# Interleaving the two heads of a pair in the attention score and value matmuls on the tensor engine

A Trainium2 kernel in raw Bass, reviewed for correctness before it was run.

## The reference

~~~python
import math
import jax, jax.numpy as jnp
from jax import lax
import numpy as np
D_MODEL = 1024
BATCH = 1
SEQ = 512
DEPTH = 2
CHUNK = 64
N_A_LAYERS = DEPTH // 2
N_B_LAYERS = DEPTH - N_A_LAYERS
SSM_GROUP = 16
SSM_GROUPS = D_MODEL // SSM_GROUP
SSM_STATE = 64
N_HEADS = 16
HEAD_DIM = D_MODEL // N_HEADS
Q_BLOCK = 128
PEER_HEADS = 8
PEER_NKEYS = 128
PEER_EXPERTS = PEER_NKEYS * PEER_NKEYS
PEER_TOPK = 16
PEER_QDIM = 256
PEER_TOK_BLOCK = 128
PLE_DIM = 256
ALPHA = (2 * DEPTH) ** 0.25
BETA = (8 * DEPTH) ** -0.25
LN_EPS = 1e-5
kernel_name = "yoco_s5_stickbreak_peer_trunk"
def layer_norm(h, g, b):
    hf = h.astype(jnp.float32)
    mu = jnp.mean(hf, axis=-1, keepdims=True)
    var = jnp.mean(jnp.square(hf - mu), axis=-1, keepdims=True)
    y = (hf - mu) * lax.rsqrt(var + LN_EPS)
    return (y * g.astype(jnp.float32) + b.astype(jnp.float32)).astype(h.dtype)
def s5_mixer(h, w_in, lam_re, lam_im, log_dt, b_re, b_im, c_re, c_im, d_skip, w_glu):
    bsz, seq, _ = h.shape
    f32 = jnp.float32
    u = (h @ w_in).astype(f32)
    ug = u.reshape(bsz, seq, SSM_GROUPS, SSM_GROUP)
    lam = lax.complex(lam_re.astype(f32), lam_im.astype(f32))
    dt = jnp.exp(log_dt.astype(f32))[:, None]
    a_bar = jnp.exp(lam * dt)
    b_cplx = lax.complex(b_re.astype(f32), b_im.astype(f32))
    b_bar = ((a_bar - 1.0) / lam)[..., None] * b_cplx
    bu = lax.complex(jnp.einsum('bsgc,gpc->bsgp', ug, jnp.real(b_bar)),
                     jnp.einsum('bsgc,gpc->bsgp', ug, jnp.imag(b_bar)))
    a_seq = jnp.broadcast_to(a_bar[None, None], (1, seq, SSM_GROUPS, SSM_STATE))
    def combine(left, right):
        a_l, b_l = left
        a_r, b_r = right
        return a_l * a_r, a_r * b_l + b_r
    _, states = lax.associative_scan(combine, (a_seq, bu), axis=1)
    y = (jnp.einsum('bsgp,gcp->bsgc', jnp.real(states), c_re.astype(f32))
         - jnp.einsum('bsgp,gcp->bsgc', jnp.imag(states), c_im.astype(f32)))
    y = y.reshape(bsz, seq, D_MODEL) + d_skip.astype(f32) * u
    y = jax.nn.gelu(y).astype(h.dtype)
    val, gate = jnp.split(y @ w_glu, 2, axis=-1)
    return val * jax.nn.sigmoid(gate)
def shared_kv(h, g, b, w_kv):
    bsz, seq, _ = h.shape
    k, v = jnp.split(layer_norm(h, g, b) @ w_kv, 2, axis=-1)
    return (k.reshape(bsz, seq, N_HEADS, HEAD_DIM), v.reshape(bsz, seq, N_HEADS, HEAD_DIM))
def stick_breaking_mixer(h, w_q, w_o, k, v):
    bsz, seq, _ = h.shape
    q = (h @ w_q).reshape(bsz, seq, N_HEADS, HEAD_DIM)
    scale = HEAD_DIM ** -0.5
    outs = []
    for blk in range(seq // Q_BLOCK):
        t0 = blk * Q_BLOCK
        t1 = t0 + Q_BLOCK
        qb, kb, vb = q[:, t0:t1], k[:, :t1], v[:, :t1]
        z = jnp.einsum('bqhd,bkhd->bhqk', qb, kb).astype(jnp.float32) * scale
        mask = jnp.arange(t1)[None, :] < jnp.arange(t0, t1)[:, None]
        log_keep = jnp.where(mask, jax.nn.log_sigmoid(-z), 0.0)
        later = lax.cumsum(log_keep, axis=3, reverse=True) - log_keep
        w = jnp.where(mask, jnp.exp(jax.nn.log_sigmoid(z) + later), 0.0)
        outs.append(jnp.einsum('bhqk,bkhd->bqhd', w.astype(vb.dtype), vb))
    o = jnp.concatenate(outs, axis=1).reshape(bsz, seq, D_MODEL)
    return o @ w_o
def peer_ffn(h, w_q, k1, k2, u_tab, v_tab):
    bsz, seq, _ = h.shape
    n_tok = bsz * seq
    xt = h.reshape(n_tok, D_MODEL)
    q = (xt @ w_q).reshape(n_tok, PEER_HEADS, PEER_QDIM).astype(jnp.float32)
    q1, q2 = jnp.split(q, 2, axis=-1)
    s1 = jnp.einsum('thd,nd->thn', q1, k1.astype(jnp.float32))
    s2 = jnp.einsum('thd,nd->thn', q2, k2.astype(jnp.float32))
    v1, i1 = lax.top_k(s1, PEER_TOPK)
    v2, i2 = lax.top_k(s2, PEER_TOPK)
    cand = (v1[..., :, None] + v2[..., None, :]).reshape(n_tok, PEER_HEADS, PEER_TOPK * PEER_TOPK)
    sc, ci = lax.top_k(cand, PEER_TOPK)
    e1 = jnp.take_along_axis(i1, ci // PEER_TOPK, axis=-1)
    e2 = jnp.take_along_axis(i2, ci % PEER_TOPK, axis=-1)
    idx = e1 * PEER_NKEYS + e2
    gates = jax.nn.softmax(sc, axis=-1)
    n_blk = n_tok // PEER_TOK_BLOCK
    def block(args):
        xb, ib, gb = args
        act = jnp.einsum('td,thkd->thk', xb, u_tab[ib]).astype(jnp.float32)
        wgt = (gb * jax.nn.gelu(act)).astype(xb.dtype)
        return jnp.einsum('thk,thkd->td', wgt, v_tab[ib])
    out = lax.map(block, (xt.reshape(n_blk, PEER_TOK_BLOCK, D_MODEL),
                          idx.reshape(n_blk, PEER_TOK_BLOCK, PEER_HEADS, PEER_TOPK),
                          gates.reshape(n_blk, PEER_TOK_BLOCK, PEER_HEADS, PEER_TOPK)))
    return out.reshape(bsz, seq, D_MODEL).astype(h.dtype)
def setup_inputs(seed: int = 0) -> dict:
    key = jax.random.key(seed)
    ks = jax.random.split(key, 32)
    f32 = jnp.float32
    def nrm(k, shape, std):
        return std * jax.random.normal(k, shape, f32)
    D, G, P = D_MODEL, SSM_GROUPS, SSM_STATE
    x = nrm(ks[0], (BATCH, SEQ, D), 1.0)
    p = nrm(ks[1], (DEPTH, BATCH, SEQ, PLE_DIM), 1.0)
    ln_mix_g = 1.0 + nrm(ks[2], (DEPTH, D), 0.02)
    ln_mix_b = nrm(ks[3], (DEPTH, D), 0.02)
    ln_ffn_g = 1.0 + nrm(ks[4], (DEPTH, D), 0.02)
    ln_ffn_b = nrm(ks[5], (DEPTH, D), 0.02)
    ssm_w_in = nrm(ks[6], (N_A_LAYERS, D, D), D ** -0.5)
    ssm_lam_re = -0.5 * jnp.exp(nrm(ks[7], (N_A_LAYERS, G, P), 0.01))
    ssm_lam_im = math.pi * jnp.arange(P, dtype=f32)[None, None, :] + nrm(ks[8], (N_A_LAYERS, G, P), 0.01)
    ssm_log_dt = jax.random.uniform(ks[9], (N_A_LAYERS, G), f32, math.log(1e-3), math.log(1e-1))
    ssm_b_re = nrm(ks[10], (N_A_LAYERS, G, P, SSM_GROUP), (2 * SSM_GROUP) ** -0.5)
    ssm_b_im = nrm(ks[11], (N_A_LAYERS, G, P, SSM_GROUP), (2 * SSM_GROUP) ** -0.5)
    ssm_c_re = nrm(ks[12], (N_A_LAYERS, G, SSM_GROUP, P), P ** -0.5)
    ssm_c_im = nrm(ks[13], (N_A_LAYERS, G, SSM_GROUP, P), P ** -0.5)
    ssm_d = nrm(ks[14], (N_A_LAYERS, D), 1.0)
    ssm_w_glu = jnp.concatenate([nrm(ks[15], (N_A_LAYERS, D, D), BETA * D ** -0.5),
                                 nrm(ks[16], (N_A_LAYERS, D, D), D ** -0.5)], axis=-1)
    kv_ln_g = 1.0 + nrm(ks[17], (D,), 0.02)
    kv_ln_b = nrm(ks[18], (D,), 0.02)
    w_kv = jnp.concatenate([nrm(ks[19], (D, D), D ** -0.5),
                            nrm(ks[20], (D, D), BETA * D ** -0.5)], axis=-1)
    sb_w_q = nrm(ks[21], (N_B_LAYERS, D, D), D ** -0.5)
    sb_w_o = nrm(ks[22], (N_B_LAYERS, D, D), BETA * D ** -0.5)
    peer_w_q = nrm(ks[23], (DEPTH, D, PEER_HEADS * PEER_QDIM), D ** -0.5)
    peer_k1 = nrm(ks[24], (DEPTH, PEER_NKEYS, PEER_QDIM // 2), (PEER_QDIM // 2) ** -0.5)
    peer_k2 = nrm(ks[25], (DEPTH, PEER_NKEYS, PEER_QDIM // 2), (PEER_QDIM // 2) ** -0.5)
    peer_u = nrm(ks[26], (DEPTH, PEER_EXPERTS, D), D ** -0.5)
    peer_v = nrm(ks[27], (DEPTH, PEER_EXPERTS, D), BETA)
    ple_w = nrm(ks[28], (DEPTH, PLE_DIM, D), PLE_DIM ** -0.5)
    ple_gate = nrm(ks[29], (DEPTH, D, D), D ** -0.5)
    return {"x": x, "p": p, "ln_mix_g": ln_mix_g, "ln_mix_b": ln_mix_b,
            "ln_ffn_g": ln_ffn_g, "ln_ffn_b": ln_ffn_b, "ssm_w_in": ssm_w_in,
            "ssm_lam_re": ssm_lam_re, "ssm_lam_im": ssm_lam_im, "ssm_log_dt": ssm_log_dt,
            "ssm_b_re": ssm_b_re, "ssm_b_im": ssm_b_im, "ssm_c_re": ssm_c_re,
            "ssm_c_im": ssm_c_im, "ssm_d": ssm_d, "ssm_w_glu": ssm_w_glu,
            "kv_ln_g": kv_ln_g, "kv_ln_b": kv_ln_b, "w_kv": w_kv,
            "sb_w_q": sb_w_q, "sb_w_o": sb_w_o, "peer_w_q": peer_w_q,
            "peer_k1": peer_k1, "peer_k2": peer_k2, "peer_u": peer_u, "peer_v": peer_v,
            "ple_w": ple_w, "ple_gate": ple_gate}
def reference(x, p, ln_mix_g, ln_mix_b, ln_ffn_g, ln_ffn_b, ssm_w_in, ssm_lam_re, ssm_lam_im,
              ssm_log_dt, ssm_b_re, ssm_b_im, ssm_c_re, ssm_c_im, ssm_d, ssm_w_glu,
              kv_ln_g, kv_ln_b, w_kv, sb_w_q, sb_w_o, peer_w_q, peer_k1, peer_k2,
              peer_u, peer_v, ple_w, ple_gate):
    h = x
    k_sh = None
    v_sh = None
    for i in range(DEPTH):
        if i < N_A_LAYERS:
            mix = s5_mixer(h, ssm_w_in[i], ssm_lam_re[i], ssm_lam_im[i], ssm_log_dt[i],
                           ssm_b_re[i], ssm_b_im[i], ssm_c_re[i], ssm_c_im[i],
                           ssm_d[i], ssm_w_glu[i])
        else:
            if i == N_A_LAYERS:
                k_sh, v_sh = shared_kv(h, kv_ln_g, kv_ln_b, w_kv)
            j = i - N_A_LAYERS
            mix = stick_breaking_mixer(h, sb_w_q[j], sb_w_o[j], k_sh, v_sh)
        h = layer_norm(ALPHA * h + mix, ln_mix_g[i], ln_mix_b[i])
        ffn = peer_ffn(h, peer_w_q[i], peer_k1[i], peer_k2[i], peer_u[i], peer_v[i])
        h = layer_norm(ALPHA * h + ffn, ln_ffn_g[i], ln_ffn_b[i])
        h = h + jax.nn.sigmoid(h @ ple_gate[i]) * (p[i] @ ple_w[i])
    return h
_drawn_inputs = setup_inputs
def setup_inputs(seed=0):
    import zlib
    import numpy as np
    out = dict(_drawn_inputs(seed))
    spreads = {}
    factors = {'ssm_lam_re': 8.0, 'kv_ln_g': 6.69, 'kv_ln_b': 6.206}
    for name, (base, spread) in spreads.items():
        noise = np.random.default_rng([zlib.crc32(name.encode()), seed]).standard_normal(out[name].shape)
        drawn = base * np.exp(spread * noise) if base else spread * noise
        out[name] = __import__('jax').numpy.asarray(drawn.astype(out[name].dtype))
    for name, factor in factors.items():
        out[name] = (out[name] * factor).astype(out[name].dtype)
    return out
~~~

## The kernel before

This version passed the check below.

Parts that the change does not touch are left out, as marked.

~~~python
import math
from contextlib import ExitStack, contextmanager
import numpy as np
import concourse.bass as bass
from concourse import mybir
ALU = mybir.AluOpType
ACT = mybir.ActivationFunctionType
AX_X = mybir.AxisListType.X
F32 = mybir.dt.float32
U32 = mybir.dt.uint32
P = 128
D = 1024
T = 512
DEPTH = 2
KC = D // P
TB = T // P
HALF = 512
CHB = 4
GROUP = 16
PAIRS = D // (2 * GROUP)
SEG = 256
LEVELS = 8
HEADS = 16
HD = D // HEADS
PH = 8
NKEYS = 128
EXPERTS = NKEYS * NKEYS
TOPK = 16
SLOTS = PH * TOPK
RING = 8
TURN = 2 * RING
V_BEHIND = 4
PLE = 256
ALPHA = (2 * DEPTH) ** 0.25
LN_EPS = 1e-5
LOWEST = -3.0e38
MASKED = -1.0e30
ARENA = 36900
WSLOTS = 2
ROUND = 1.5 * 2.0 ** 23
TWO_PI_HI = 6.28125
TWO_PI_LO = 2 * math.pi - TWO_PI_HI
PI_BELOW = 3.1415925
HB = TB // 2
TH = T // 2
GROUPS = SLOTS // 4
# ... lines 47 to 64 left out
def build(nc, a, out):
    ctx = ExitStack()
    with ctx:
        def sb(name, cols, dt=F32):
            return ctx.enter_context(nc.sbuf_tensor(name, [P, cols], dt))
        def sem(name):
            return ctx.enter_context(nc.semaphore(name))
        ps = ctx.enter_context(nc.psum_tensor("ps", [P, 8, HALF], F32))
        def bank(n):
            return ps[:, n, :]
        h = sb("h", TB * D)
        wring = sb("wring", WSLOTS * KC * HALF)
# ... lines 77 to 136 left out
        KV_AT = here[0]
        KT = place(KC * T)
        V = place(TB * D)
        sgm = [arena[:, here[0] + HALF * q:here[0] + HALF * (q + 1)] for q in range(2)]
        QT = place(KC * TH)
        hTh = place(KC * TH)
        glu_w = [[arena[:, o + g * KC * HALF:o + (g + 1) * KC * HALF] for g in range(2)] for o in (RING * D, KV_AT)]
        dyn = here[0]
        q_sb = [place(TH, dyn if n == 0 else None) for n in range(4)]
        val = [place(HB * TOPK) for _ in range(2)]
        key = [place(HB * SLOTS) for _ in range(2)]
# ... lines 148 to 158 left out
        plw = place(2 * D, dyn)
        pTs = place(2 * TH)
        sgp = [place(HALF) for _ in range(2)]
        hk = place(HB * D, dyn)
        hkT = place(KC * TH)
        ZW = [384, 896]
        ez = [place(ZW[1], dyn if e == 0 else None) for e in range(2)]
        sp_ = [place(ZW[1]) for _ in range(2)]
        def first_q(hf, kb):
            return max(kb - HB * hf, 0) * P
        def strip_at(hf, kb):
            return kb * TH if hf == 0 or kb < 3 else 3 * TH
        def hk_blocks(hf):
            return range(HB * (hf + 1))
        s = {n: sem(n) for n in (
# ... lines 174 to 177 left out
            "scores_full", "scores_read", "gap_set", "gap_exp", "idx_set", "routed", "u_used", "v_used", "diag_set",
            "ffn_full", "ffn_read", "z_full", "z_exp", "soft_set", "sum_full", "weights_set", "o_full", "o_copied")}
        u_in = [sem(f"u_in{r}") for r in range(RING)]
        v_in = [sem(f"v_in{r}") for r in range(RING)]
# ... lines 182 to 188 left out
        W = {"glu": [piece(a["w_glu"], g * D) for g in range(2)]}
# ... lines 190 to 200 left out
        H = {}
# ... lines 202 to 211 left out
        LN_LOADS = [("ln_mix", 0)] + 2 * [("ln_ffn", 0), ("kv", 0), ("ln_mix", 1)] + [("ln_ffn", 1)]
        TILE = {}
        FREE_AT = {}
        NORM, TURN_OVER, PRODUCTS = HB, HB, 2 * HB
        ATTENTION = 3 * HEADS // 2 + 1
        STEPS_ROUTE = 2 * (PH + 1) + 2 * HB + 2
        STEPS_PLE = NORM + TURN_OVER + PRODUCTS
        STEPS_PLE_BLOCK = 1 + 1 + 2
        STEPS_FIRST = [TURN_OVER + STEPS_ROUTE, NORM + TURN_OVER + STEPS_ROUTE]
        STEPS_BETWEEN = STEPS_PLE + NORM + 2 * TURN_OVER + 3 * PRODUCTS + ATTENTION + PRODUCTS + NORM + TURN_OVER + STEPS_ROUTE
# ... lines 222 to 241 left out
        SIDE = [(n0, HB + tb) for n0 in range(2) for tb in range(HB)]
        SIDE_STEPS = {HB + 2 * ((1, 4, 8)[p - 1] + g) + 1: (p, g) for p in range(1, len(SIDE)) for g in range(2)}
        @block.tensor
        def _(pe):
# ... lines 246 to 253 left out
                    i = pe.matmul(bank(6 + q), win[q][:, k * P:(k + 1) * P], xT[:, k * T:(k + 1) * T], start=(k == 0), stop=(k == KC - 1))
                if k1 == KC:
                    i.then_inc(s["u_full"], 1)
            def turn_b(b, q):
                pe.wait_ge(s["u_copied"], b + 1)
                pe.wait_ge(s["bbar_set"], b * 7 + 7)
                for r in range(4):
                    i = pe.transpose(ps[:, 6 + q, r * P:(r + 1) * P], bbd[q][r], ident[:, :])
                i.then_inc(s["bt_full"], 1)
            def bu_of(b, q, j, pair):
                rows = slice(32 * j, 32 * j + 32)
                if j == 0:
                    pe.wait_ge(s["bt_copied"], 4 * b + 4)
                if not (isinstance(pair, int) and pair < 2):
                    pe.wait_ge(s["bu_read"], pair - 1)
                for r in range(2):
                    for g in range(2):
                        i = pe.matmul(ps[:, 2 * (j % 2) + r, g * SEG:(g + 1) * SEG], bT[q][2 * g + r][rows, :],
                                      ub[q][rows, g * SEG:(g + 1) * SEG], start=True, stop=True)
                i.then_inc(s["bu_full"], 1)
            def y_of(b, q, j):
                rows = slice(32 * j, 32 * j + 32)
                if j == 0:
                    if not first(b):
                        pe.wait_ge(s["y_taken"], b)
                    pe.matmul(bank(4 + q), dgD[q], ub[q], start=True, stop=False, skip_group_check=True)
                    pe.wait_ge(s["c_turned"], b * 2 + 2)
                pe.wait_ge(s["prods_set"], b * CHB + (j + 1))
                for k in range(4):
                    for g in range(2):
                        i = pe.matmul(ps[rows, 4 + q, g * SEG:(g + 1) * SEG], cbd[q][2 * g + k // 2][:, 32 * j:32 * j + 32],
                                      prod[j % 2][k][:, g * SEG:(g + 1) * SEG], start=False, stop=(k == 3), skip_group_check=True)
                i.then_inc(s["pair_done"], 1)
            def main(b, q, turn=None, last=False):
                for j in range(CHB):
                    if j < CHB - 2:
                        bu_of(b, q, j + 2, b * CHB + (j + 2))
                    elif not last:
                        bu_of(b + 1, 1 - q, j - 2, b * CHB + (j + 2))
                    if turn is not None and j < 2:
                        feed(b + 1, 1 - q, turn, j * KC // 2, (j + 1) * KC // 2)
                        if j == 1:
                            turn_b(b + 1, 1 - q)
                    y_of(b, q, j)
            for b in range(2):
                feed(b, b, 0, 0, KC)
                turn_b(b, b)
            for j in range(2):
                bu_of(0, 0, j, j)
            main(0, 0)
            with pe.Fori(0, KC // 2 - 1) as it:
                main(2 * it + 1, 1, it + 1)
                main(2 * it + 2, 0, it + 1)
            main(KC - 1, 1, last=True)
            def tile(key):
                t = TILE[key] = len(TILE)
                if t >= 4:
                    pe.wait_ge(s["lin_free"], t - 3)
                return bank(t % 4)
            def linear(key, mats, cols=HALF):
                o = tile(key)[:, 0:cols]
                for k, (lhs, rhs) in enumerate(mats):
                    i = pe.matmul(o, lhs, rhs, start=(k == 0), stop=(k == len(mats) - 1))
                i.then_inc(s["lin_full"], 1)
            def rows(key, src, width, at, n):
                linear(key, [(src[:, k * width + at:k * width + at + P], w_at(n % WSLOTS, k)) for k in range(KC)])
            def columns(key, src, m, n):
                linear(key, [(w_at(n % WSLOTS, k, m * P, (m + 1) * P), src[:, k * TH:(k + 1) * TH]) for k in range(KC)], TH)
            def have(n):
                pe.wait_ge(s[f"w_in{n % WSLOTS}"], 16 * (n // WSLOTS + 1))
            def used(n):
                FREE_AT[n] = len(TILE)
            def copied():
                pe.wait_ge(s["lin_free"], len(TILE))
            def turn_over(what, hf, src, base, tbs=None):
                for tb in tbs or range(HB * hf, HB * hf + HB):
                    pe.wait_ge(s["h_set"], H[what + (tb,)])
                    for q in range(2):
                        b = tile(("turn", what, tb, q))
                        for k in range(4):
                            o = (tb - base) * D + (4 * q + k) * P
                            i = pe.transpose(b[:, k * P:(k + 1) * P], src[:, o:o + P], ident[:, :])
                        i.then_inc(s["lin_full"], 1)
                    yield
            def column_steps(what, hf, src):
                copied()
                for n0 in range(2):
                    n = W[what, hf][n0]
                    have(n)
                    for m in range(4):
                        columns((what, hf, n0, m), src, m, n)
                        if m == 3:
                            used(n)
                        if m % 2:
                            yield
            def row_steps(what, hf, src):
                copied()
                for n0 in range(2):
                    n = W[what, hf][n0]
                    have(n)
                    for tb in range(HB):
                        rows((what, hf, n0, tb), src, TH, tb * P, n)
                        if tb == HB - 1:
                            used(n)
                        yield
            def route(l, hf):
                copied()
                for hh in range(PH + 1):
                    if hh < PH:
                        n = W["pq", l, hf][hh // 2]
                        have(n)
                        columns(("pq", l, hf, hh, 0), hTh, 2 * (hh % 2), n)
                    yield
                    if hh < PH:
                        columns(("pq", l, hf, hh, 1), hTh, 2 * (hh % 2) + 1, n)
                        if hh % 2:
                            used(n)
                    if hh > 0:
                        g = hh - 1
                        seq = (2 * l + hf) * PH + g
                        pe.wait_ge(s["lin_free"], TILE["pq", l, hf, g, 1] + 1)
                        pe.wait_ge(s["k_in"], 32 * (l + 1))
                        if seq >= 2:
                            pe.wait_ge(s["scores_read"], seq - 1)
                        for sd in range(2):
                            for tb in range(HB):
                                c = (sd * HB + tb) * P
                                i = pe.matmul(ps[:, 4 + g % 2, c:c + P], q_sb[2 * (g % 2) + sd][:, tb * P:(tb + 1) * P],
                                              k12s[:, sd * NKEYS:(sd + 1) * NKEYS], start=True, stop=True)
                        i.then_inc(s["scores_full"], 1)
                    yield
                for _ in range(2 * HB + 2):
                    yield
            def ple(l, hf):
                for _ in range(HB):
                    yield
                yield from turn_over(("ffn", l), hf, h, 0)
                copied()
                pe.wait_ge(s["ple_in"], 32 * (2 * l + hf + 1))
                for n0 in range(2):
                    n = W["pg", l, hf][n0]
                    have(n)
                    for tb in range(HB):
                        rows(("pg", l, hf, n0, tb), hTh, TH, tb * P, n)
                        linear(("pw", l, hf, n0, tb), [(pTs[:, k * TH + tb * P:k * TH + (tb + 1) * P],
                                                        plw[:, k * D + n0 * HALF:k * D + (n0 + 1) * HALF]) for k in range(2)])
                        if tb == HB - 1:
                            used(n)
                        yield
            def ple_block(l, tb):
                yield
                yield from turn_over(("ffn", l), 1, h, 0, [tb])
                copied()
                pe.wait_ge(s["ple_in"], 32 * (2 * l + 2))
                for n0 in range(2):
                    n = W["pg", l, 1][n0]
                    have(n)
                    rows(("pg", l, 1, n0, tb), hTh, TH, (tb - HB) * P, n)
                    linear(("pw", l, 1, n0, tb), [(pTs[:, k * TH + (tb - HB) * P:k * TH + (tb - HB + 1) * P],
                                                   plw[:, k * D + n0 * HALF:k * D + (n0 + 1) * HALF]) for k in range(2)])
                    yield
            def strip(hf, hd, kb, c0=0, c1=None):
                w = TH - first_q(hf, kb)
                o = strip_at(hf, kb) + c0
                return ps[:, 2 * (hd % 2) + o // HALF, :][:, o % HALF:o % HALF + (w if c1 is None else c1) - c0]
            def scores(hf, hd):
                rw = slice(64 * (hd % 2), 64 * (hd % 2) + 64)
                c = hd // 2
                if hf * HEADS + hd >= 2:
                    pe.wait_ge(s["weights_set"], hf * HEADS + hd - 1)
                for kb in hk_blocks(hf):
                    i = pe.matmul(strip(hf, hd, kb), KT[rw, c * T + kb * P:c * T + (kb + 1) * P],
                                  QT[rw, c * TH + first_q(hf, kb):(c + 1) * TH], start=(kb % 2 == 0), stop=True,
                                  skip_group_check=True)
                i.then_inc(s["z_full"], 1)
            def log_weights(hf, hd):
                pe.wait_ge(s["soft_set"], 2 * (hf * HEADS + hd) + 2)
                x = sp_[hd % 2]
                for kb in hk_blocks(hf):
                    for jb in hk_blocks(hf):
                        if jb >= kb:
                            o = strip_at(hf, jb)
                            i = pe.matmul(strip(hf, hd, kb, first_q(hf, jb) - first_q(hf, kb)), ntri[:, :] if jb == kb else nones[:, :],
                                          x[:, o:o + TH - first_q(hf, jb)], start=False, stop=True, skip_group_check=True)
                    if kb >= HB * hf:
                        i = pe.matmul(strip(hf, hd, kb, 0, P), ident[:, :], hide[:, :], start=False, stop=True,
                                      skip_group_check=True)
                i.then_inc(s["sum_full"], 1)
            def values(hf, hd):
                rw = slice(64 * (hd % 2), 64 * (hd % 2) + 64)
                seq = hf * HEADS + hd
                pe.wait_ge(s["weights_set"], seq + 1)
                if seq >= 2:
                    pe.wait_ge(s["o_copied"], seq - 1)
                for kb in hk_blocks(hf):
                    o = strip_at(hf, kb)
                    i = pe.matmul(ps[rw, 4, first_q(hf, kb):TH], V[:, kb * D + hd * HD:kb * D + (hd + 1) * HD],
                                  ez[hd % 2][:, o:o + TH - first_q(hf, kb)], start=(kb == 0), stop=True, skip_group_check=True)
                i.then_inc(s["o_full"], 1)
            def attention(hf):
                copied()
                pe.wait_ge(s["scores_read"], (2 + hf) * PH)
                for hd in range(0, HEADS, 2):
                    for e in range(2):
                        if hd > 0:
                            values(hf, hd - 2 + e)
                    for e in range(2):
                        scores(hf, hd + e)
                    yield
                    yield
                    for e in range(2):
                        log_weights(hf, hd + e)
                    yield
                for e in range(2):
                    values(hf, HEADS - 2 + e)
                yield
            def between_layers(hf):
                yield from ple(0, hf)
                for _ in range(HB):
                    yield
                yield from turn_over(("kv", 1), hf, hk, HB * hf)
                yield from turn_over(("ple", 0), hf, h, 0)
                yield from column_steps("k", hf, hkT)
                yield from row_steps("v", hf, hkT)
                yield from column_steps("q", hf, hTh)
                yield from attention(hf)
                pe.wait_ge(s["o_copied"], (hf + 1) * HEADS)
                yield from row_steps("o", hf, QT)
                for _ in range(HB):
                    yield
                yield from turn_over(("mix", 1), hf, h, 0)
                yield from route(1, hf)
            def block_start(l, tb):
                if l * TB + tb > 0:
                    pe.wait_ge(s["ffn_read"], l * TB + tb)
                for n0 in range(2):
                    pe.matmul(bank(6 + n0), zrow[0:1, 0:P], zrow[0:1, :], start=True, stop=False, skip_group_check=True)
            def block_end(l, tb):
                for n0 in range(2):
                    i = pe.matmul(bank(6 + n0), zrow[0:1, 0:P], zrow[0:1, :], start=False, stop=True, skip_group_check=True)
                i.then_inc(s["ffn_full"], 1)
            def group(l, tb, n, g, j=0):
                pe.wait_ge(s["diag_set"], n + (TURN + 4) + j * TURN)
                for r in range(4):
                    q = (4 * g + r) % RING
                    pe.wait_ge(v_in[q], 16 * ((n + r) // RING + 1) + j * 16 * (TURN // RING))
                    for n0 in range(2):
                        i = pe.matmul(bank(6 + n0), diag[q], v_ring[q][:, n0 * HALF:(n0 + 1) * HALF],
                                      start=False, stop=False, skip_group_check=True)
                    i.then_inc(s["v_used"], 1)
            def block_loop(l, tb):
                n = (l * TB + tb) * SLOTS
                block_start(l, tb)
                for g in range(4):
                    group(l, tb, n + 4 * g, g)
                with pe.Fori(1, SLOTS // TURN) as j:
                    for g in range(4):
                        group(l, tb, n + 4 * g, g, j)
                block_end(l, tb)
            pe.wait_ge(s["y_taken"], KC + 1)
            pe.wait_ge(s["bu_read"], PAIRS)
            for n0 in range(2):
                if n0 == 0:
                    for g in range(2):
                        have(W["glu"][g])
                else:
                    pe.wait_ge(s["glu_w_in1"], 32)
                for tb in range(HB):
                    for g in range(2):
                        o = [yT[:, k * T + tb * P:k * T + (tb + 1) * P] for k in range(KC)]
                        linear(("glu", n0, tb, g), [(o[k], w_at(g, k) if n0 == 0 else glu_w[1][g][:, k * HALF:(k + 1) * HALF])
                                                    for k in range(KC)])
                if n0 == 0:
                    for g in range(2):
                        used(W["glu"][g])
            def side_glu(p, g):
                n0, tb = SIDE[p]
                if p > 0:
                    pe.wait_ge(s["side_free"], p)
                for k in range(KC):
                    i = pe.matmul(bank(6 + g), yT[:, k * T + tb * P:k * T + (tb + 1) * P],
                                  glu_w[n0][g][:, k * HALF:(k + 1) * HALF], start=(k == 0), stop=(k == KC - 1))
                i.then_inc(s["side_full"], 1)
            def beside_route(n):
                if n in SIDE_STEPS:
                    side_glu(*SIDE_STEPS[n])
            pe.wait_ge(s["glu_w_in0"], 32)
            for g in range(2):
                side_glu(0, g)
            def first_route(hf):
                if hf == 1:
                    for _ in range(HB):
                        yield
                yield from turn_over(("mix", 0), hf, h, 0)
                yield from route(0, hf)
            alone(STEPS_FIRST[0], first_route(0), beside_route)
            pe.wait_ge(s["side_free"], len(SIDE))
            pe.sem_inc(s["v_used"], RING)
            weave(0, [0], group, STEPS_FIRST[1], first_route(1), 0, block_start, block_end)
            block_loop(0, 1)
            weave(0, [2, 3], group, STEPS_BETWEEN, between_layers(0), 0, block_start, block_end)
            weave(1, [0, 1], group, STEPS_BETWEEN, between_layers(1), 0, block_start, block_end)
            weave(1, [2], group, STEPS_PLE, ple(1, 0), 0, block_start, block_end)
            weave(1, [HB + 1], group, STEPS_PLE_BLOCK, ple_block(1, HB), 0, block_start, block_end)
            alone(STEPS_PLE_BLOCK, ple_block(1, HB + 1))
        @block.scalar
        def _(act):
            step = Steps(act, s["act_step"])
            act.wait_ge(s["par_in"], 80)
            act.sem_inc(s["y_taken"], 1)
            act.activation(par["dt"], par["dt"], ACT.Exp).then_inc(s["sin_done"], 1)
            act.wait_ge(s["dve_step"], 1)
            act.activation(par["rho"], par["t0"], ACT.Exp).then_inc(s["sin_done"], 1)
            act.wait_ge(s["dve_step"], 7)
            act.activation(par["s"], par["th"], ACT.Sin).then_inc(s["sin_done"], 1)
            act.activation(par["t1"], par["th"], ACT.Sin, scale=0.5).then_inc(s["sin_done"], 1)
            def pre(b, q, turn):
                act.wait_ge(s["u_full"], b + 1)
                if not first(turn):
                    act.wait_ge(s["pair_done"], (b - 1) * CHB)
                act.copy(ub[q], bank(6 + q)).then_inc(s["u_copied"], 1)
                act.wait_ge(s["bt_full"], b + 1)
                for r in range(4):
                    act.copy(bT[q][r], ps[:, 6 + q, r * P:(r + 1) * P]).then_inc(s["bt_copied"], 1)
            def main(b, q):
                act.wait_ge(s["pair_done"], b * CHB + CHB)
                act.activation(yT[:, bass.ds(b * T, T)], bank(4 + q), ACT.Gelu_apprx_tanh).then_inc(s["y_taken"], 1)
            pre(0, 0, 0)
            pre(1, 1, 0)
            with act.Fori(0, KC // 2 - 1) as it:
                main(2 * it, 0)
                pre(2 * it + 2, 0, it + 1)
                main(2 * it + 1, 1)
                pre(2 * it + 3, 1, it + 1)
            main(KC - 2, 0)
            main(KC - 1, 1)
            def store(tb):
                act.wait_ge(s["h_set"], H["ple", 1, tb])
                act.dma_start(out[tb * P:(tb + 1) * P, :], hb(tb)).then_inc(s["out_done"], 16)
            def gate(key, dst, n):
                t = TILE[key]
                act.wait_ge(s["lin_full"], t + 2)
                if n >= 2:
                    act.wait_ge(s["lin_free"], t - 2)
                act.activation(dst, bank(t % 4), ACT.Sigmoid).then_inc(s["gate_sig"], 1)
            lns = [0]
            def root(tbs):
                lns[0] += 1
                act.wait_ge(s["var_set"], lns[0])
                act.activation(rstd[:, tbs], rstd[:, tbs], ACT.Sqrt).then_inc(s["std_set"], 1)
            def evacuate(key, dst, cols=HALF, scale=None, tiles=False):
                t = TILE[key]
                act.wait_ge(s["lin_full"], t + 1)
                src = bank(t % 4)[:, 0:cols]
                if tiles:
                    src = src.rearrange("p (k t) -> p k t", k=4)
                if scale is None:
                    act.copy(dst, src).then_inc(s["lin_free"], 1)
                else:
                    act.mul(dst, src, scale).then_inc(s["lin_free"], 1)
            def turn_over(what, hf, dst, tbs=None):
                for tb in tbs or range(HB * hf, HB * hf + HB):
                    for q in range(2):
                        o = (tb - HB * hf) * P
                        evacuate(("turn", what, tb, q),
                                 dst[:, q * 4 * TH:(q + 1) * 4 * TH].rearrange("p (k t) -> p k t", k=4)[:, :, o:o + P], tiles=True)
                    yield
            def norm_steps(hf):
                for tb in range(HB * hf, HB * hf + HB):
                    root(slice(tb, tb + 1))
                    yield
            def route(l, hf):
                for hh in range(PH + 1):
                    for sd in range(2):
                        if hh < PH:
                            evacuate(("pq", l, hf, hh, sd), q_sb[2 * (hh % 2) + sd], TH)
                        yield
                for n in range(2 * HB + 2):
                    if n == 1:
                        act.wait_ge(s["gap_set"], 2 * l + hf + 1)
# ... lines 634 to 644 left out
            def ple_block(l, tb):
                root(slice(tb, tb + 1))
                yield
                yield from turn_over(("ffn", l), 1, hTh, [tb])
# ... lines 649 to 651 left out
            def column_steps(what, hf, place_of, scale=None):
                for n0 in range(2):
                    for m in range(4):
                        evacuate((what, hf, n0, m), place_of(4 * n0 + m), TH, scale)
                        if m % 2:
                            yield
            def strips(hf, hd):
                return ps[:, 2 * (hd % 2):2 * (hd % 2) + 2, :].rearrange("p b n -> p (b n)")[:, 0:ZW[hf]]
            def soft(hf, hd):
                x = ez[hd % 2][:, 0:ZW[hf]]
                seq = 3 * (hf * HEADS + hd)
                act.wait_ge(s["z_full"], hf * HEADS + hd + 1)
                act.activation(x, strips(hf, hd), ACT.Abs).then_inc(s["z_exp"], 1)
                act.wait_ge(s["z_exp"], seq + 1)
                act.activation(x, x, ACT.Exp, scale=-1.0).then_inc(s["z_exp"], 1)
                act.wait_ge(s["z_exp"], seq + 2)
                act.activation(x, x, ACT.Ln, bias=1.0).then_inc(s["z_exp"], 1)
            def outputs(hf, hd):
                rw = slice(64 * (hd % 2), 64 * (hd % 2) + 64)
                act.wait_ge(s["o_full"], hf * HEADS + hd + 1)
                act.copy(QT[rw, (hd // 2) * TH:(hd // 2 + 1) * TH], ps[rw, 4, 0:TH]).then_inc(s["o_copied"], 1)
            def attention(hf):
                for hd in range(0, HEADS, 2):
                    for e in range(2):
                        if hd > 0:
# ... lines 677 to 681 left out
                    for e in range(2):
                        act.wait_ge(s["sum_full"], hf * HEADS + hd + e + 1)
                        act.activation(ez[e][:, 0:ZW[hf]], strips(hf, hd + e), ACT.Exp).then_inc(s["weights_set"], 1)
                    yield
                for e in range(2):
                    outputs(hf, HEADS - 2 + e)
                yield
            def between_layers(hf):
# ... lines 690 to 692 left out
                yield from turn_over(("ple", 0), hf, hTh)
                yield from column_steps("k", hf, lambda c: KT[:, c * T + hf * TH:c * T + (hf + 1) * TH])
                for n0 in range(2):
                    for tb in range(HB):
                        o = (HB * hf + tb) * D + n0 * HALF
                        evacuate(("v", hf, n0, tb), V[:, o:o + HALF])
                        yield
                yield from column_steps("q", hf, lambda c: QT[:, c * TH:(c + 1) * TH], HD ** -0.5)
                yield from attention(hf)
                for _ in range(4):
# ... lines 703 to 739 left out
            act.sem_inc(s["diag_set"], TURN)
            root(slice(0, HB))
            def side_gate(p):
                if p < 2:
# ... lines 744 to 771 left out
        def _(dve):
# ... lines 773 to 846 left out
            def pre(b, q, turn):
# ... lines 848 to 859 left out
                for r, op in ((0, ALU.subtract), (1, ALU.add)):
                    o4 = bbd[q][r].rearrange("p (j c) -> p j c", j=CHB)
                    for g in range(2):
                        pp = slice(64 * g, 64 * g + 64)
                        dve.tensor_tensor(o4[pp, :, GROUP * g:GROUP * g + GROUP], m[2 * r][pp], m[2 * r + 1][pp],
                                          op).then_inc(s["bbar_set"], 1)
# ... lines 866 to 929 left out
            with step.loop(KC // 2 - 1, 2 * (per_pre + CHB * per_main)) as it:
                main(2 * it + 1, 1, it + 1)
                main(2 * it + 2, 0, it + 1)
            main(KC - 1, 1, last=True)
            dve.wait_ge(s["h_in"], 16)
            gates_seen = [0]
# ... lines 936 to 949 left out
            def layer_norm(what, tbs, dst, base, last):
# ... lines 951 to 977 left out
                if last:
                    loads[0] += 1
                    dve.sem_inc(s["lnp_free"], 1)
            def norm_steps(what, hf, dst, base, last=True):
                for tb in range(HB * hf, HB * hf + HB):
                    layer_norm(what, [tb], dst, base, last and tb % HB == HB - 1)
# ... lines 984 to 987 left out
            def route(l, hf):
                seq = 2 * l + hf
                yield from nothing(3)
                for hh in range(PH):
                    e = hh % 2
                    dve.wait_ge(s["scores_full"], seq * PH + hh + 1)
                    todo = [(tb, sd) for tb in range(HB) for sd in range(2)]
                    def S(tb, sd):
                        return ps[:, 4 + e, (sd * HB + tb) * P:(sd * HB + tb + 1) * P]
                    def kv8(tb, sd, c):
                        return val[sd][:, tb * TOPK + 8 * c:tb * TOPK + 8 * c + 8]
# ... lines 999 to 1014 left out
                    step.settle()
                    dve.wait_ge(s["scores_read"], seq * PH + hh + 1)
                    for tb, sd in todo:
                        step.did(dve.max(kv8(tb, sd, 1), rest[2 * tb + sd]))
# ... lines 1019 to 1056 left out
                for tb in range(HB):
                    cols = slice(tb * SLOTS, (tb + 1) * SLOTS)
                    for sd in range(2):
                        tt(eq.rearrange("p (n j) -> p n j", j=TOPK), ksel[sd][:, cols].unsqueeze(2).to_broadcast([P, SLOTS, TOPK]),
# ... lines 1061 to 1074 left out
                    yield
                dve.wait_ge(s["gap_exp"], seq + 1)
                step.did(dve.tensor_reduce(rsum, g3, AX_X, ALU.add))
                step.settle()
# ... lines 1079 to 1102 left out
            def attention(hf):
                for hd in range(0, HEADS, 2):
                    yield
                    for e in range(2):
                        x, w = sp_[e], ZW[hf]
                        zf = ps[:, 2 * e:2 * e + 2, :].rearrange("p b n -> p (b n)")[:, 0:w]
                        dve.wait_ge(s["z_exp"], 3 * (hf * HEADS + hd + e) + 3)
                        stt(x[:, 0:w], zf, 0.0, ez[e][:, 0:w], ALU.max, ALU.add)
                        step.settle()
                        for kb in range(HB * hf, HB * hf + HB):
                            v = x[:, strip_at(hf, kb):strip_at(hf, kb) + P]
                            dve.tensor_tensor(v, v, seen[:, :], ALU.mult).then_inc(s["soft_set"], 1)
                    yield
# ... lines 1116 to 1135 left out
            def ffn_sum(k):
                dve.wait_ge(s["ffn_full"], k + 1)
                dve.scalar_tensor_tensor(out=hb(k % TB), in0=hb(k % TB), scalar=ALPHA,
                                         in1=ps[:, 6:8, :].rearrange("p b n -> p (b n)"), op0=ALU.mult,
                                         op1=ALU.add).then_inc(s["ffn_read"], 1)
                dve.wait_ge(s["ffn_read"], k + 1)
# ... lines 1142 to 1283 left out
        def _(sp):
# ... lines 1285 to 1329 left out
            def load_embedding(l, hf):
# ... lines 1331 to 1336 left out
                sp.dma_start(pTs.rearrange("p (k n) -> p k n", k=2),
                             a["pT"][l].rearrange("(k p) n -> p k n", p=P)[:, :, hf * TH:(hf + 1) * TH]).then_inc(s["ple_in"], 16)
            for n in range(WSLOTS):
                load_piece(n)
# ... lines 1341 to 1360 left out
def kernel(**inputs):
# ... lines 1362 to 1388 left out
    for name, x in arrays.items():
        x = _np.ascontiguousarray(x)
        feeds[f"in_{name}"] = x
        aps[name] = nc.dram_tensor(f"in_{name}", x.shape, _mybir.dt.from_np(x.dtype), kind="ExternalInput").ap()
    out = nc.dram_tensor("out", (T, D), _mybir.dt.float32, kind="ExternalOutput").ap()
# ... lines 1394 to 1397 left out
~~~

## The change

The score matmuls of an even and an odd head contract over partitions 0–63 and 64–127, and their value matmuls write output partitions 0–63 and 64–127. Each therefore uses half of the array. The change issues the two heads alternately, key block by key block, so that neighbouring matmuls fall on different row tiles (scores) or column tiles (values) and can overlap. `scores` and `values` now take a pair. They make both heads' waits first and raise `z_full` or `o_full` on each head's last key block.

~~~diff
--- before.py
+++ after.py
@@ -415,18 +415,21 @@
             def strip(hf, hd, kb, c0=0, c1=None):
                 w = TH - first_q(hf, kb)
                 o = strip_at(hf, kb) + c0
                 return ps[:, 2 * (hd % 2) + o // HALF, :][:, o % HALF:o % HALF + (w if c1 is None else c1) - c0]
-            def scores(hf, hd):
-                rw = slice(64 * (hd % 2), 64 * (hd % 2) + 64)
-                c = hd // 2
-                if hf * HEADS + hd >= 2:
-                    pe.wait_ge(s["weights_set"], hf * HEADS + hd - 1)
+            def scores(hf, pair):
+                for hd in pair:
+                    if hf * HEADS + hd >= 2:
+                        pe.wait_ge(s["weights_set"], hf * HEADS + hd - 1)
                 for kb in hk_blocks(hf):
-                    i = pe.matmul(strip(hf, hd, kb), KT[rw, c * T + kb * P:c * T + (kb + 1) * P],
-                                  QT[rw, c * TH + first_q(hf, kb):(c + 1) * TH], start=(kb % 2 == 0), stop=True,
-                                  skip_group_check=True)
-                i.then_inc(s["z_full"], 1)
+                    for hd in pair:
+                        rw = slice(64 * (hd % 2), 64 * (hd % 2) + 64)
+                        c = hd // 2
+                        i = pe.matmul(strip(hf, hd, kb), KT[rw, c * T + kb * P:c * T + (kb + 1) * P],
+                                      QT[rw, c * TH + first_q(hf, kb):(c + 1) * TH], start=(kb % 2 == 0), stop=True,
+                                      skip_group_check=True)
+                        if kb == hk_blocks(hf)[-1]:
+                            i.then_inc(s["z_full"], 1)
             def log_weights(hf, hd):
                 pe.wait_ge(s["soft_set"], 2 * (hf * HEADS + hd) + 2)
                 x = sp_[hd % 2]
                 for kb in hk_blocks(hf):
@@ -438,35 +441,34 @@
                     if kb >= HB * hf:
                         i = pe.matmul(strip(hf, hd, kb, 0, P), ident[:, :], hide[:, :], start=False, stop=True,
                                       skip_group_check=True)
                 i.then_inc(s["sum_full"], 1)
-            def values(hf, hd):
-                rw = slice(64 * (hd % 2), 64 * (hd % 2) + 64)
-                seq = hf * HEADS + hd
-                pe.wait_ge(s["weights_set"], seq + 1)
-                if seq >= 2:
-                    pe.wait_ge(s["o_copied"], seq - 1)
+            def values(hf, pair):
+                for hd in pair:
+                    pe.wait_ge(s["weights_set"], hf * HEADS + hd + 1)
+                    if hf * HEADS + hd >= 2:
+                        pe.wait_ge(s["o_copied"], hf * HEADS + hd - 1)
                 for kb in hk_blocks(hf):
-                    o = strip_at(hf, kb)
-                    i = pe.matmul(ps[rw, 4, first_q(hf, kb):TH], V[:, kb * D + hd * HD:kb * D + (hd + 1) * HD],
-                                  ez[hd % 2][:, o:o + TH - first_q(hf, kb)], start=(kb == 0), stop=True, skip_group_check=True)
-                i.then_inc(s["o_full"], 1)
+                    for hd in pair:
+                        rw = slice(64 * (hd % 2), 64 * (hd % 2) + 64)
+                        o = strip_at(hf, kb)
+                        i = pe.matmul(ps[rw, 4, first_q(hf, kb):TH], V[:, kb * D + hd * HD:kb * D + (hd + 1) * HD],
+                                      ez[hd % 2][:, o:o + TH - first_q(hf, kb)], start=(kb == 0), stop=True, skip_group_check=True)
+                        if kb == hk_blocks(hf)[-1]:
+                            i.then_inc(s["o_full"], 1)
             def attention(hf):
                 copied()
                 pe.wait_ge(s["scores_read"], (2 + hf) * PH)
                 for hd in range(0, HEADS, 2):
-                    for e in range(2):
-                        if hd > 0:
-                            values(hf, hd - 2 + e)
-                    for e in range(2):
-                        scores(hf, hd + e)
+                    if hd > 0:
+                        values(hf, (hd - 2, hd - 1))
+                    scores(hf, (hd, hd + 1))
                     yield
                     yield
                     for e in range(2):
                         log_weights(hf, hd + e)
                     yield
-                for e in range(2):
-                    values(hf, HEADS - 2 + e)
+                values(hf, (HEADS - 2, HEADS - 1))
                 yield
             def between_layers(hf):
                 yield from ple(0, hf)
                 for _ in range(HB):
~~~

## The check

The check is the build for the chip, then a run in the instruction-level simulator with its race detector on. The run must end, and the outputs must be finite and agree with the reference within bounds. The ways it can end:

A. it passes
B. a data race: two accesses to the same memory (SBUF, PSUM or DRAM) that nothing orders, a PSUM bank conflict among them
C. a semaphore race: a wait that different increments can meet, or an increment or clear that is not ordered with a wait and can change what the wait sees
D. deadlock or hang: instructions wait on each other for ever, whether the build finds the cycle, the simulator stops, or the run times out
E. NaN or inf turns up in an output or on the way
F. wrong values: finite, but they differ from the reference by more than the check allows
G. a read of memory that was never written or still holds another tile's data, or an access out of bounds
H. the build refuses the kernel: no space, an operand or instruction that the hardware rules do not allow, or a check of the builder such as low-precision accumulation
I. the chip stops the program with an error

## The review, before the run

**PSUM bank 4 in `values` (least trusted).** Two accumulation groups are now open in one bank at once. The order is even kb=0 (`start=True`), odd kb=0 (`start=True`), even kb=1 (`start=False`), and so on.
- If the odd head's start cleared the written-bits of the whole bank on all partitions, the even head's kb=1 would overwrite instead of add.
- `ps[rw, 4, ...]` puts the even head on partitions 0–63 (quadrants 0 and 1) and the odd head on 64–127 (quadrants 2 and 3).
- The Trainium skill's PSUM page scopes a start's clear to the bank and the 32-partition quadrants that the matmul writes. It says groups in different quadrants of one bank are independent.
- M is 64, so there is no rounding into the neighbour's quadrants, and `skip_group_check=True` stays.
- This is safe unless the simulator's clear is coarser than that rule. The earlier version never tested it, because the even group finished before the odd one started.

**Score banks.** `strip` uses bank `2 * (hd % 2) + o // HALF`, so even heads use banks 0–1 and odd heads 2–3.
- Concurrent row tiles never write the same bank.
- In half 1 the strips start at 0, 256, 512 and 768, with widths 256, 256, 256 and 128.
- `start=(kb % 2 == 0)` opens each bank once per head, and kb=1 and kb=3 overwrite where the bits are clear. The other head's starts hit other banks.
- Half 0 has widths 256 and 128 in one bank per head.

**Readers beside writers.**
- ScalarE's Abs on the even strips starts at the even `z_full`, while PE may still write the odd head's last block. Those are different banks.
- ScalarE's copy of `ps[0:64, 4]` may overlap the odd head's last value matmul on partitions 64–127. Those are different quadrants, and the passing version already had this overlap.

**Semaphore counts.** `if kb == hk_blocks(hf)[-1]` is true once per head, because a range can be indexed.
- `z_full` and `o_full` rise by 2 per pair, even first, both from the in-order PE queue. The ScalarE thresholds `hf * HEADS + hd + 1` still match.
- For pair (2,3), `scores` waits for `weights_set` at 1 and 2. `values` for (2,3) waits for `weights_set` at 3 and 4 and `o_copied` at 1 and 2.
- In half 1, the first `scores` waits for 15 and 16, which half 0 supplies. `values` for (0,1) waits for `weights_set` at 17 and 18 and `o_copied` at 15 and 16.
- Every wait is the old one or is made earlier, so no ordering has been loosened.

**Deadlock.** `values` now holds the even head until the odd head's weights exist.
- ScalarE makes both weights in one loop that depends only on `sum_full`. PE raised that for both heads in `log_weights` before `values`.
- The `o_copied` that is awaited belongs to the previous pair. Its `o_full` was raised one round earlier.
- `scores` adds no wait that the preceding `values` has not already met. No cycle exists.
- The number of yields per pair is still three, plus one at the end, so `ATTENTION` holds.

**Buffer reuse.**
- `ez`: ScalarE overwrites it after the next pair's `z_full`. Both value groups precede that in PE order.
- `sp_`: its next write follows `z_exp` of the new pair, which follows `sum_full` of the old one.
- DVE's read of the strips precedes `soft_set`, then `sum_full`, then `weights_set`, which gates the next scores.
- `QT`: `outputs` overwrites column c only after `o_full`, long after both heads' scores on column c.

**Operands.** The slices of `KT`, `QT`, `V` and `ez` are unchanged, as are the start partitions 0 and 64. Each head keeps its accumulation order over kb, so the numerics are the same.

**After attention.** The final `values` waits for both weights, and the existing `o_copied` wait guards bank 4 before `route`.

Chances: A 88, B 3, C 2, D 1, E 0.5, F 4, G 0.5, H 0.8, I 0.2.

Forecast: A.

## The result

The version passed the check. It also gave the right result on a Trainium2 chip.

## Why

**Two open groups in bank 4.** In `values` the order is now even kb=0, odd kb=0, even kb=1, odd kb=1, both heads writing `ps[rw, 4, first_q(hf, kb):TH]` with `start=(kb == 0)`. The even head's group is still open when the odd head's start clears written-bits.

What keeps the sums right is `rw = slice(64 * (hd % 2), 64 * (hd % 2) + 64)`. The even head writes quadrants 0 and 1, the odd head quadrants 2 and 3. The Trainium skill's PSUM page scopes a start's clear to the bank and the quadrants written, so the even bits survive. The same page allows different column tiles to write disjoint partitions of one bank at the same time.

Had the two heads shared partitions and used different columns of bank 4, the odd start would have cleared the even head's bits. Even kb=1 would then overwrite kb=0's part. The order before the change would have hidden this, because the even head finished its group first. That slip was not run.

**Score banks.** Even and odd heads contract over different partition halves, so their neighbouring matmuls are different row tiles. These may not write one bank together. `strip` keeps them apart with `2 * (hd % 2) + o // HALF`: banks 0–1 for even heads, 2–3 for odd.

Within a head in half 1 the strips start at 0, 256, 512 and 768. So `start=(kb % 2 == 0)` is the first write of each bank, and odd kb fills columns whose bits are clear. Alternating the heads does not disturb this, since the other head's starts land in other banks.

**Increment counts.** `if kb == hk_blocks(hf)[-1]` stands inside `for hd in pair`, so each head raises `z_full` and `o_full` once, even first. ScalarE waits for `hf * HEADS + hd + 1`, as before.

If a single `then_inc` had stayed after both loops, the first pair would raise `z_full` to 1 only. In PE order, `log_weights` of head 1 stands before the next `scores`. It waits for `soft_set` at 4. That needs head 1's `z_exp`, whose chain starts with `z_full` at 2. Every later increment of `z_full` is behind the waiting PE, so this would be a deadlock (not run).

**Earlier waits.** `values` now waits for both heads' `weights_set` before any matmul. In PE order both `log_weights` calls come first and raise `sum_full` twice, which is all that ScalarE's weight loop waits for.

The `o_copied` threshold `hf * HEADS + hd - 1` belongs to the pair before. For pair (2,3) it is 1 and 2, and both `o_full` increments were issued in the preceding `values`. Had the wait asked for the current pair's own copy, PE would wait for something that only its later matmuls can start.

**Reuse of `ez`.** ScalarE overwrites `ez` in `soft` after the next pair's `z_full`. PE issues `values` for the old pair before `scores` for the new one, and its matmuls complete in program order. Both heads' reads are therefore over. With these two calls swapped, `z_full` would no longer give that order; it would rest on ScalarE's `o_full` wait in `outputs`, if that stands before `soft` (those lines are left out).

**What stays open.** No run leaves one of these protections out, so none is isolated by experiment. Neither result says whether the paired matmuls overlapped in time or whether the kernel became faster.

## On a chip

A simulator pass does not by itself show that silicon clears written-bits per quadrant, nor that overlapping column tiles in bank 4 and row tiles in banks 0–3 raise no collision. The Trainium skill's PSUM page describes both rules as those of the hardware, and the reported chip run gave the right result. How far the matmuls really overlapped there is not shown.

## The review in hindsight

The forecast was right. The deciding step was the one on bank 4: `ps[rw, 4, ...]` puts the even head in quadrants 0 and 1 and the odd head in 2 and 3, so two starts in one bank do not clear each other's bits. The reservation, "unless the simulator's clear is coarser than that rule", was fair: the earlier order never had both groups open. The passing run is what a clear limited to quadrants predicts.

The counts also held: one increment per head through `hk_blocks(hf)[-1]`, and waits that are the old ones or earlier ones.

There is one real gap. For bank 4 the review argued about written-bits and about ScalarE's copy beside the odd head's last matmul. It did not close the separate question of two column tiles writing one bank at the same moment, although overlap is the point of the change. The rule on column tiles and row tiles answers it. For the scores, the review did check that concurrent row tiles use different banks.

## What to carry to other kernels

When accumulation groups that ran one after another are interleaved, check for each pair of open groups whether they share a bank and a 32-partition quadrant. If they do, the second start clears the first group's written-bits, and that group's next matmul can overwrite its sum. Check concurrency apart from this: column tiles may write one bank on disjoint partitions, while different row tiles of one tiling mode that write the same bank and quadrant need a wait or an explicit drain between them, or different banks. When a function goes from one item to a pair, recount the increments per item, and place each hoisted wait after the instructions that lead to its increment.
